# A change to a kernel

A Trainium2 kernel in Tile for eight cores. Each change is traced through the code before it is run; then its result is given, and at the end why.

## The inputs

From the reference program:

~~~python
D_MODEL = 1024
BATCH = 1
SEQ = 512
DEPTH = 1
DEC_BATCH = 1
DEC_SEQ = 1024
PAST_LEN = 128
D_MIX = D_MODEL
A_WIDTH = D_MIX // 2
B_WIDTH = D_MIX - A_WIDTH
CHUNK = 128
A_HEADS = 4
A_HEAD_DIM = A_WIDTH // A_HEADS
POOL_WINDOWS = (2, 4, 8, 16)
B_GROUPS = len(POOL_WINDOWS)
B_GROUP_DIM = B_WIDTH // B_GROUPS
N_GROUPS = 4
EXPERTS_PER_GROUP = 8
N_EXPERTS = N_GROUPS * EXPERTS_PER_GROUP
TOP_K = 2
D_EXPERT = D_MODEL // 2
ROW_BLOCK = 128
N_MOD = 6
LN_EPS = 1e-5
ALPHA = (2.0 * DEPTH) ** 0.25
BETA = (8.0 * DEPTH) ** -0.25
kernel_name = "hybrid_sgu_pool_hmoe_encoder"
_drawn_inputs = setup_float32
def setup_float32(seed: int = 0) -> dict:
    key = jax.random.key(0)
    ks = jax.random.split(key, 26)
    L = DEPTH
    def nrm(k, shape, s):
        return jax.random.normal(k, shape, jnp.float32) * s
    return {
        "x_prompt": nrm(ks[0], (BATCH, SEQ, D_MODEL), 1.0),
        "x_sample": nrm(ks[1], (DEC_BATCH, DEC_SEQ, D_MODEL), 1.0),
        "c_prompt": nrm(ks[2], (BATCH, D_MODEL), 1.0),
        "c_sample": nrm(ks[3], (DEC_BATCH, D_MODEL), 1.0),
        "w_ada": nrm(ks[4], (L, D_MODEL, N_MOD * D_MODEL), D_MODEL ** -0.5),
        "b_ada": nrm(ks[5], (L, N_MOD * D_MODEL), 0.02),
        "w_in": nrm(ks[6], (L, D_MODEL, 2 * A_WIDTH + B_WIDTH), D_MODEL ** -0.5),
        "v_norm_g": 1.0 + nrm(ks[7], (L, A_WIDTH), 0.02),
        "v_norm_b": nrm(ks[8], (L, A_WIDTH), 0.02),
        "w_spatial": nrm(ks[9], (L, A_HEADS, CHUNK, CHUNK), CHUNK ** -0.5),
        "b_spatial": 1.0 + nrm(ks[10], (L, A_HEADS, CHUNK), 0.1),
        "w_pool": nrm(ks[11], (L, B_GROUPS, B_GROUP_DIM, B_GROUP_DIM), B_GROUP_DIM ** -0.5),
        "pool_scale": 1.0 + nrm(ks[12], (L, B_WIDTH), 0.1),
        "w_out": nrm(ks[13], (L, D_MIX, D_MODEL), BETA * D_MIX ** -0.5),
        "ln1_g": 1.0 + nrm(ks[14], (L, D_MODEL), 0.02),
        "ln1_b": nrm(ks[15], (L, D_MODEL), 0.02),
        "w_route_group": nrm(ks[16], (L, D_MODEL, N_GROUPS), D_MODEL ** -0.5),
        "b_route_group": nrm(ks[17], (L, N_GROUPS), 0.01),
        "w_route_expert": nrm(ks[18], (L, D_MODEL, N_EXPERTS), D_MODEL ** -0.5),
        "b_route_expert": nrm(ks[19], (L, N_GROUPS, EXPERTS_PER_GROUP), 0.01),
        "w_gate_up": nrm(ks[20], (L, N_EXPERTS, D_MODEL, 2 * D_EXPERT), D_MODEL ** -0.5),
        "w_down": nrm(ks[21], (L, N_EXPERTS, D_EXPERT, D_MODEL), BETA * D_EXPERT ** -0.5),
        "ln2_g": 1.0 + nrm(ks[22], (L, D_MODEL), 0.02),
        "ln2_b": nrm(ks[23], (L, D_MODEL), 0.02),
    }
def setup_float32(seed=0):
    import zlib
    import numpy as np
    out = dict(_drawn_inputs(seed))
    spreads = {}
    factors = {'v_norm_g': 5.944,
     'v_norm_b': 8.0,
     'b_route_group': 20.694,
     'b_route_expert': 13.566,
     'ln2_g': 7.961,
     'ln2_b': 8.214,
     'b_spatial': 3.036,
     'pool_scale': 2.76}
    for name, (base, spread) in spreads.items():
        noise = np.random.default_rng([zlib.crc32(name.encode()), seed]).standard_normal(out[name].shape)
        drawn = base * np.exp(spread * noise) if base else spread * noise
        out[name] = __import__('jax').numpy.asarray(drawn.astype(out[name].dtype))
    for name, factor in factors.items():
        out[name] = (out[name] * factor).astype(out[name].dtype)
    return out
def setup_inputs():
    return {k: jnp.asarray(v).astype(jnp.bfloat16) for k, v in setup_float32(0).items()}
~~~

## The kernel

This version passes the check below. Parts that the changes do not touch are left out, as marked.

~~~python
import numpy as np
import ml_dtypes
import concourse.bass as bass
from concourse import mybir
from concourse.libnrt import get_dma_mask_from_physical, logical_to_physical_core_id
from concourse.replica_groups import CoreAddress
F32 = mybir.dt.float32
BF = mybir.dt.bfloat16
I32 = mybir.dt.int32
U32 = mybir.dt.uint32
U16 = mybir.dt.uint16
AF = mybir.ActivationFunctionType
OP = mybir.AluOpType
AX = mybir.AxisListType
ALPHA = 2.0 ** 0.25
EPS = 1e-5
GROUPS = [list(range(8))]
ALL = ("core_a", "core_b", "hbm")
WINDOWS = (2, 4, 8, 16)
CAP = 96
WMAX = 384
NPOS = 21
def input_shard_spec():
    return {}
# ... lines 25 to 71 left out
def kernel(tc, ins, outs):
    nc = tc.nc
    PE, ACT, DVE, POOL, SP = nc.tensor, nc.scalar, nc.vector, nc.gpsimd, nc.sync
# ... lines 75 to 85 left out
    recvb = nc.dram_tensor("recvb", [1536, 1024], BF)
    hrecv = nc.dram_tensor("hrecv", [1536, 1024], BF)
# ... lines 88 to 90 left out
    cp = es.enter_context(tc.tile_pool(name="cp", bufs=1))
    pp = es.enter_context(tc.tile_pool(name="pp", bufs=4, space=bass.MemoryType.PSUM))
    pt = es.enter_context(tc.tile_pool(name="pt", bufs=2, space=bass.MemoryType.PSUM))
    pst = es.enter_context(tc.tile_pool(name="pst", bufs=1, space=bass.MemoryType.PSUM))
    def mm(shape=(128, 512), dt=F32, name="mm"):
        return pp.tile(list(shape), dt, tag="mm", name=name)
    def tp(shape, dt, name="tp"):
        return pt.tile(list(shape), dt, tag="tp", name=name)
    def tt(eng, out, a, b, op):
        return eng.tensor_tensor(out=out, in0=a, in1=b, op=op)
    def after(inst, *earlier):
        for e in earlier:
            tc.add_manual_dep(inst.ins, e.ins.name, mybir.DependencyInfo(mybir.DependencyClass.NoSync, mybir.DependencyReason.DATA),
                              reason="queue order")
    def ts(eng, out, a, s1, s2, o0, o1=None):
        if o1 is None:
            return eng.tensor_scalar(out=out, in0=a, scalar1=s1, scalar2=None, op0=o0)
        else:
            return eng.tensor_scalar(out=out, in0=a, scalar1=s1, scalar2=s2, op0=o0, op1=o1)
    pid = nc.sync.partition_id()
    cf = cp.tile([128, 512], F32, name="cf")
    cb = cp.tile([128, 864], BF, name="cb")
    eid = cp.tile([128, 4], F32, name="eid")
    wgu = cp.tile([128, 24, 1024], BF, tag="wgu", name="wgu")
    wdn = cp.tile([128, 12, 1024], BF, name="wdn")
    wgu3 = cp.tile([128, 8, 1024], BF, name="wgu3")
    wdn3 = cp.tile([128, 4, 1024], BF, name="wdn3")
    modT = cp.tile([128, 2, 48], F32, name="modT")
    vecs = cp.tile([128, 24], F32, name="vecs")
    x1s = cp.tile([128, 1024], BF, name="x1s")
    x1p = cp.tile([64, 1024], BF, name="x1p")
    g2s = cp.tile([128, 1024], BF, name="g2s")
    g2p = cp.tile([128, 1024], BF, name="g2p")
    g2v = cp.tile([128, 2, 8], F32, name="g2v")
    wts = cp.tile([128, 2, 2], F32, name="wts")
    gidx = cp.tile([128, 2, 2], I32, name="gidx")
    idb = cb[:, 0:128]
    idf = cf[:, 0:128]
    epsT = cp.tile([128, 2], F32, name="epsT")
    DVE.memset(epsT[:, 0:1], EPS)
    DVE.memset(epsT[:, 1:2], EPS / (ALPHA * ALPHA))
    ebase = cp.tile([128, 4], F32, name="ebase")
    DVE.memset(ebase[:], float(np.e))
    mhalf = cp.tile([128, 2, 1], F32, name="mhalf")
    DVE.memset(mhalf[:], -0.5)
    junk = cp.tile([128, 2], F32, name="junk")
    def warm(k, *earlier):
        ps = mm(name="warm")
        for _ in range(k):
            after(PE.matmul(ps[:], lhsT=cb[:, 256:384], rhs=cb[:, 0:512], start=True, stop=True), *earlier)
    def mod(b, i, kt=None):
        return modT[:, b, 8 * i:8 * i + 8] if kt is None else modT[:, b, 8 * i + kt:8 * i + kt + 1]
    fp_cm = tc.tile_pool(name="fp", bufs=1)
    fp = fp_cm.__enter__()
    crow = fp.tile([16, 128], BF, name="crow")
    wada = wgu3
    bada = fp.tile([1, 768], BF, tag="up", name="bada")
    vrow = fp.tile([24, 128], BF, name="vrow")
# ... lines 149 to 155 left out
    win = cp.tile([128, 8, 1536], BF, tag="big", name="win")
    win_v = ins["w_in"][0].rearrange("(k p) n -> p k n", p=128)
    def load_win(i):
        SP.dma_start(out=win[:, :, 512 * i:512 * i + 512], in_=win_v[:, :, 512 * i:512 * i + 512])
    xA = fp.tile([128, 1024], BF, tag="dg0", name="xA")
    xB = fp.tile([128, 1024], BF, tag="dg1", name="xB")
    xC = fp.tile([32, 1024], BF, name="xC")
# ... lines 163 to 165 left out
    last = pid > 6
    def rng(v, hi):
        return nc.s_assert_within(v, 0, hi, skip_runtime_bounds_check_because="pid < 8 keeps the rows inside the tensor")
# ... lines 169 to 175 left out
    POOL.dma_start(out=vrow[0:4, :], in_=ins["v_norm_g"].rearrange("a (k c) -> (a k) c", c=128))
    POOL.dma_start(out=vrow[4:8, :], in_=ins["pool_scale"].rearrange("a (k c) -> (a k) c", c=128))
    POOL.dma_start(out=vrow[8:16, :], in_=ins["ln1_g"].rearrange("a (k c) -> (a k) c", c=128))
    POOL.dma_start(out=vrow[16:24, :], in_=ins["ln1_b"].rearrange("a (k c) -> (a k) c", c=128))
    POOL.dma_start(out=cf[:], in_=cf_d[:, :])
    wr = fp.tile([128, 8, 36], BF, name="wr")
    br = fp.tile([1, 36], BF, name="br")
    POOL.dma_start(out=br[:, 0:4], in_=ins["b_route_group"][:, :])
    POOL.dma_start(out=br[:, 4:36], in_=ins["b_route_expert"].rearrange("a g e -> a (g e)"))
    vnb = fp.tile([128, 512], BF, tag="vnb", name="vnb")
    bsA = fp.tile([1, 4, 192], BF, tag="bsA", name="bsA")
    POOL.dma_start(out=bsA[:, :, 64:192], in_=ins["b_spatial"][:, :, :])
    bb = fp.tile([128, 1544], BF, tag="bb", name="bb")
    b1 = bb[:, 0:768].rearrange("p (g t) -> p g t", g=4)
    b2 = bb[:, 768:1536].rearrange("p (g t) -> p g t", g=4)
    wsS = fp.tile([128, 4, 128], BF, tag="wsS", name="wsS")
    wsP = fp.tile([64, 4, 128], BF, tag="wsP", name="wsP")
    wpool = fp.tile([128, 4, 128], BF, name="wpool")
    ws_v = ins["w_spatial"][0].rearrange("h q p -> q h p")
    wsq = ws_v[bass.ds(par * 64, 64), :, :]
    def load_expert(j, parts=(0, 1, 2)):
        gu = wgu3[:, 0:8, :] if j == 3 else wgu[:, 8 * j:8 * j + 8, :]
        dn = wdn3[:, 0:4, :] if j == 3 else wdn[:, 4 * j:4 * j + 4, :]
        for q in parts:
            if q < 2:
                SP.dma_start(out=gu[:, 4 * q:4 * q + 4, :],
                             in_=ins["w_gate_up"][0][bass.ds(pid + 8 * j, 1), 512 * q:512 * q + 512, :].rearrange(
                                 "e (k p) n -> p (e k) n", p=128))
            else:
                SP.dma_start(out=dn, in_=ins["w_down"][0][bass.ds(pid + 8 * j, 1)].rearrange("e (k p) n -> p (e k) n", p=128))
    ACT.activation(out=junk[:, 0:1], in_=epsT[:, 0:1], func=AF.Silu)
    silc = fp.tile([16, 128], BF, name="silc")
    s_i = ACT.activation(out=silc[:], in_=crow[:], func=AF.Silu)
    after(ACT.activation(out=junk[:, 1:2], in_=epsT[:, 0:1], func=AF.Gelu_apprx_tanh), s_i)
    ct_ps = tp([128, 16], BF)
    PE.transpose(ct_ps[:], silc[:], idb[0:16, 0:16])
    cT = fp.tile([128, 16], BF, name="cT")
    DVE.tensor_copy(out=cT[:], in_=ct_ps[:])
    cTv = cT[:].rearrange("p (b k) -> p k b", b=2)
    adaS = [fp.tile([2, 256], F32, name="adaS1"), fp.tile([2, 512], F32, name="adaS2")]
    adaR = [fp.tile([32, 128], F32, name="adaR1"), fp.tile([64, 128], F32, name="adaR2")]
    def ada(part):
        c0, c1 = ((0, 256), (256, 768))[part]
        ps = mm((2, c1 - c0))
        PE.matmul(ps[:], lhsT=cb[0:1, 256:258], rhs=bada[:, c0:c1], start=True, stop=False)
        for kt in range(8):
            last_ada = PE.matmul(ps[:], lhsT=cTv[:, kt, :], rhs=wada[:, kt, c0:c1], start=False, stop=(kt == 7))
        DVE.tensor_copy(out=adaS[part][:], in_=ps[:])
        return last_ada
    def ada_send(part):
        with tc.collective(replica_groups=GROUPS, shared_outs=[adaR[part][:]], sems=1) as cc:
            inc = cc.remote_dma_broadcast_einops(
                adaR[part][:], adaS[part][:], remote_sem=cc.sems[0], repeat="R b (k c) -> S (R b k) c",
                sizes={"c": 128, "b": 2, "k": 2 + 2 * part})
            cc.wait_inc(cc.sems[0], inc, acquire=[adaR[part][:]])
    def ada_vectors(part, *earlier):
        k, n, o = ((2, 32, 0), (4, 64, 16))[part]
        m_ps = tp([128, n], F32)
        m_i = PE.transpose(m_ps[:], adaR[part][:], idf[0:n, 0:n])
        after(m_i, *earlier)
        DVE.tensor_copy(out=modT[:, :, o:o + 8 * k].rearrange("p b (r k) -> p r b k", r=8),
                        in_=m_ps[:].rearrange("p (r b k) -> p r b k", r=8, b=2))
        return m_i
    a_i = ada(0)
    wout = cp.tile([128, 8, 1024], BF, tag="wa", name="wout")
# ... lines 241 to 244 left out
        DVE.tensor_copy(out=cell, in_=adaS[0][0:1, 255:256])
# ... lines 246 to 260 left out
    xT = fp.tile([128, 8, 288], BF, tag="xT", name="xT")
    for (src, n, c0) in ((xA, 128, 0), (xB, 128, 160), (xC, 32, 128)):
        ps = mm([128, 8, n], BF, name="xps")
# ... lines 264 to 272 left out
    DVE.tensor_copy(out=vecs[:], in_=v_ps[:])
# ... lines 274 to 276 left out
    sc1 = fp.tile([128, 2, 8], F32, name="sc1")
    ts(DVE, sc1[:], modT[:, :, 8:16], 1.0, None, OP.add)
    hT = fp.tile([128, 8, 288], BF, tag="hT", name="hT")
# ... lines 280 to 286 left out
    def rsqrt(out, var, eps):
        n, k = var.shape[0], var.shape[1]
        tt(POOL, out, var, eps[0:n].unsqueeze(1).to_broadcast([n, k, 1]), OP.add)
        tt(POOL, out, out, mhalf[0:n, 0:k], OP.pow)
    vn = fp.tile([128, 2, 512], BF, name="vn")
    vg = fp.tile([128, 2, 512], F32, tag="vg", name="vg")
    st = fp.tile([128, 2, 6], F32, name="st")
    mv = fp.tile([128, 2, 2], F32, name="mv")
    sd = fp.tile([128, 2, 2], F32, name="sd")
    for t, (c0, c1) in enumerate(((0, 128), (160, 288))):
        ps = mm()
# ... lines 298 to 300 left out
        DVE.bn_stats(out=st[:, t, :], in_=vg[:, t, :])
        DVE.bn_aggr(out=mv[:, t, :], in_=st[:, t, :])
    zp = fp.tile([128, 2, 512], BF, name="zp")
    for t, (c0, c1) in enumerate(((64, 160), (160, 288))):
        ps = mm()
# ... lines 306 to 310 left out
    DVE.tensor_copy(out=wout[0:1, 0, 0:1], in_=adaS[1][0:1, 511:512])
# ... lines 312 to 319 left out
    wsT = fp.tile([128, 4, 192], BF, name="wsT")
    ps = tp([128, 4, 192], BF)
# ... lines 322 to 324 left out
    DVE.tensor_copy(out=wsT[:], in_=ps[:])
    Cc = fp.tile([128, 4, 192], F32, tag="Cc", name="Cc")
    for h2 in range(2):
        ps = mm((128, 2, 192))
# ... lines 329 to 333 left out
    DVE.tensor_copy(out=eid[:], in_=bb[:, 1536:1540])
    up = fp.tile([128, 2, 4, 192], BF, tag="up", name="up")
    uT, plT = up[:, 0], up[:, 1]
    mixT = fp.tile([128, 8, 192], BF, tag="mixT", name="mixT")
    def pool1(g2):
        ps = mm((128, 2, 192))
        for gg in range(2):
            g = 2 * g2 + gg
            PE.matmul(ps[:, gg, :], lhsT=zp[0:96, 0, 128 * g:128 * g + 128], rhs=b1[0:96, g, :], start=True, stop=False)
            PE.matmul(ps[:, gg, 64:192], lhsT=zp[:, 1, 128 * g:128 * g + 128], rhs=b2[:, g, 64:192], start=False, stop=True)
        ACT.copy(out=plT[:, 2 * g2:2 * g2 + 2, :], in_=ps[:])
    def pool2(g2):
        ps = mm((128, 2, 192))
        for gg in range(2):
            g = 2 * g2 + gg
            PE.matmul(ps[:, gg, :], lhsT=wpool[:, g, :], rhs=plT[:, g, :], start=True, stop=True)
        for gg in range(2):
            g = 2 * g2 + gg
            ACT.activation(out=mixT[:, 4 + g, :], in_=ps[:, gg, :], func=AF.Copy, scale=vecs[:, 4 + g:5 + g])
    sgt = []
    def gate1(h2):
        ps = mm((128, 2, 192))
        for hh in range(2):
            h = 2 * h2 + hh
            PE.matmul(ps[:, hh, 0:64], lhsT=vn[:, 0, 128 * h:128 * h + 128], rhs=wsT[:, h, 0:64], start=True, stop=True)
            PE.matmul(ps[:, hh, 64:192], lhsT=vn[:, 1, 128 * h:128 * h + 128], rhs=wsT[:, h, 64:192], start=True, stop=True)
        tmp = fp.tile([128, 2, 192], F32, tag="dg%d" % h2, name="sgt")
        for hh in range(2):
            h = 2 * h2 + hh
            DVE.scalar_tensor_tensor(out=tmp[:, hh, :], in0=ps[:, hh, :], scalar=vecs[:, h:h + 1], in1=Cc[:, h, :],
                                     op0=OP.mult, op1=OP.add)
        sgt.append(tmp)
    def u_mm(m):
        ps = mm((128, 224))
        for kt in range(8):
            u_i = PE.matmul(ps[:], lhsT=win[:, kt, 128 * m:128 * m + 128], rhs=hT[:, kt, 64:288], start=(kt == 0), stop=(kt == 7))
        ACT.activation(out=uT[:, m, 0:64], in_=ps[:, 0:64], func=AF.Gelu_apprx_tanh)
        ACT.activation(out=uT[:, m, 64:192], in_=ps[:, 96:224], func=AF.Gelu_apprx_tanh)
        return u_i
# ... lines 373 to 376 left out
    gA = fp.tile([128, 2, 8], F32, name="gA")
    ts(DVE, gA[:], modT[:, :, 16:24], 1.0 / ALPHA, None, OP.mult)
    AB = fp.tile([128, 2, 2, 8], F32, name="AB")
    sc2 = fp.tile([128, 2, 8], F32, name="sc2")
# ... lines 381 to 384 left out
    wq = fp.tile([128, 2, 8, 37], BF, name="wq")
    wc = fp.tile([128, 2, 8, 36], BF, name="wc")
# ... lines 387 to 399 left out
    late = cp.tile([128, 12, 1024], BF, tag="big", name="late")
# ... lines 401 to 404 left out
    def diag(i, b, slot, eng):
        dg = late[:, slot, :].rearrange("p (k c) -> p k c", c=128)
        src = AB[:, i, b] if i < 2 else g2v[:, b, :]
        return tt(eng, dg, idb.unsqueeze(1).to_broadcast([128, 8, 128]),
           src.unsqueeze(2).to_broadcast([128, 8, 128]), OP.mult)
    def rows(i, b, slot, *earlier):
        n = 128 if b or i == 2 else 64
        dst = ((Ar, Br, (g2p, g2s))[i])[b]
        for hf in range(2):
            ps = mm()
            PE.matmul(ps[0:n, :], lhsT=cb[:, 256:256 + n], rhs=late[:, slot, 512 * hf:512 * hf + 512], start=True, stop=True)
            if i == 2 and hf:
                DVE.tensor_copy(out=dst[0:n, 512:1024], in_=ps[0:n, :])
            else:
                after(ACT.copy(out=dst[0:n, 512 * hf:512 * hf + 512], in_=ps[0:n, :]), *earlier)
    for (i, b, slot, eng) in ((0, 1, 0, POOL), (1, 1, 1, POOL), (0, 0, 8, POOL), (1, 0, 9, POOL)):
        diag(i, b, slot, eng)
    csb = fp.tile([128, 2, 72], F32, name="csb")
    for b in range(2):
        ps = mm((128, 72))
        for kt in range(8):
            PE.matmul(ps[:, 0:36], lhsT=cb[:, 256:384], rhs=wq[:, b, kt, 0:36], start=(kt == 0), stop=(kt == 7))
        for kt in range(8):
            PE.matmul(ps[:, 36:72], lhsT=cb[:, 256:384], rhs=wc[:, b, kt, :], start=(kt == 0), stop=False)
        PE.matmul(ps[:, 36:72], lhsT=cb[0:1, 256:384], rhs=br[:, :], start=False, stop=True)
        DVE.tensor_copy(out=csb[:, b, :], in_=ps[:])
    yT = fp.tile([128, 8, 192], BF, tag="hT", name="yT")
    sq = fp.tile([128, 8, 192], BF, tag="sq", name="sq")
    lgp = [pst.tile([128, 256], F32, tag="lgP", name="lgP"), pst.tile([128, 256], F32, tag="lgS", name="lgS")]
    tiles = ((1, 64, 192), (0, 0, 64))
    def stats(m):
        for b, c0, c1 in tiles:
            PE.matmul(lgp[b][0:c1 - c0, 0:37], lhsT=yT[:, m, c0:c1], rhs=wq[:, b, m, :], start=(m == 0), stop=(m == 7))
    for m in range(8):
        ps = mm((128, 192))
        order = [4, 5, 6, 7, 0, 1, 2, 3]
        for i, kt in enumerate(order):
# ... lines 442 to 452 left out
    for b, c0, c1 in tiles:
        for m in range(8):
            l_i = PE.matmul(lgp[b][0:c1 - c0, 37:38], lhsT=sq[:, m, c0:c1], rhs=cb[:, 384:385], start=(m == 0), stop=(m == 7))
    nat = []
    for (n, c0) in ((128, 64), (64, 0)):
        ps = tp([n, 1024], BF)
        for kt in range(8):
            after(PE.transpose(ps[:, 128 * kt:128 * kt + 128], yT[:, kt, c0:c0 + n], idb), l_i)
        nat.append(ps)
    lg = cp.tile([128, 2, 40], F32, name="lg")
    sv = fp.tile([128, 2, 4], F32, name="sv")
    DVE.memset(lg[64:128, 1, :], 0.0)
    DVE.memset(sv[64:128, 1, :], 1.0)
    for t, n in enumerate((128, 64)):
        DVE.tensor_copy(out=lg[0:n, t, 0:38], in_=lgp[1 - t][0:n, 0:38])
    tt(DVE, sv[:, :, 0:1], lg[:, :, 36:37], lg[:, :, 36:37], OP.mult)
    tt(DVE, sv[:, :, 0:1], lg[:, :, 37:38], sv[:, :, 0:1], OP.subtract)
    ts(DVE, sv[:, :, 0:1], sv[:, :, 0:1], 0.0, None, OP.max)
    ACT.activation(out=sv[:, :, 1], in_=sv[:, :, 0], func=AF.Sqrt, bias=epsT[:, 1:2])
    DVE.reciprocal(out=sv[:, :, 1], in_=sv[:, :, 1])
# ... lines 473 to 481 left out
        DVE.scalar_tensor_tensor(out=lg[0:n, t, 0:36], in0=csb[0:n, b, 0:36], scalar=sv[0:n, t, 2:3], in1=lg[0:n, t, 0:36],
                                 op0=OP.mult, op1=OP.add)
        DVE.scalar_tensor_tensor(out=lg[0:n, t, 0:36], in0=lg[0:n, t, 0:36], scalar=sv[0:n, t, 1:2], in1=csb[0:n, b, 36:72],
                                 op0=OP.mult, op1=OP.add)
    gm = cp.tile([128, 2, 1], F32, name="gm")
    gs = fp.tile([128, 2, 4], F32, name="gs")
    m1 = fp.tile([128, 2, 1], F32, name="m1")
    DVE.tensor_reduce(out=gm[:], in_=lg[:, :, 0:4], axis=AX.X, op=OP.max)
    tt(DVE, gs[:], lg[:, :, 0:4], gm[:].to_broadcast([128, 2, 4]), OP.is_equal)
    tt(DVE, gs[:], gs[:], cf[:, 277:281].unsqueeze(1).to_broadcast([128, 2, 4]), OP.mult)
    DVE.tensor_reduce(out=m1[:], in_=gs[:], axis=AX.X, op=OP.max)
    tt(DVE, gs[:], gs[:], m1[:].to_broadcast([128, 2, 4]), OP.is_equal)
    ts(DVE, gs[:], gs[:], -1.0, 1e30, OP.add, OP.mult)
    el = fp.tile([128, 2, 4, 8], F32, name="el")
    tt(DVE, el[:], lg[:, :, 4:36].rearrange("p t (g e) -> p t g e", g=4),
       gs[:].unsqueeze(3).to_broadcast([128, 2, 4, 8]), OP.add)
    mx = cp.tile([128, 2, 8], F32, name="mx")
    ix = cp.tile([128, 2, 8], U32, name="ix")
    rt = fp.tile([128, 2, 2], F32, name="rt")
# ... lines 501 to 503 left out
        DVE.max(out=mx[:, t, :], in_=e_t)
        DVE.max_index(out=ix[:, t, :], in_max=mx[:, t, :], in_values=e_t)
    DVE.tensor_copy(out=rt[:, 0, :], in_=ix[:, 0, 0:2])
    rt_i = DVE.tensor_copy(out=rt[0:64, 1, :], in_=ix[0:64, 1, 0:2])
    ps = tp([4, 128], F32)
    PE.transpose(ps[:], rt[:].rearrange("p t v -> p (t v)"), idf)
    rtT = fp.tile([4, 128], F32, tag="wsS", name="rtT")
    rtT_i = DVE.tensor_copy(out=rtT[:], in_=ps[:])
    rtR = fp.tile([32, 128], F32, name="rtR")
# ... lines 513 to 518 left out
    after(DVE.tensor_copy(out=h2n[1][0:1, 0:1], in_=h2n[0][0:1, 0:1]), h_i)
    tt(POOL, h2n[1], xn[1], Ar[0], OP.mult)
    h_i = tt(POOL, h2n[1], h2n[1], Br[0], OP.add)
    ge = cp.tile([128, 2, 4], F32, name="ge")
    den = cp.tile([128, 2, 2], F32, name="den")
# ... lines 524 to 536 left out
    ps = tp([128, 32], F32)
    PE.transpose(ps[:], rtR[:], idf[0:32, 0:32])
    info = cp.tile([128, 32], F32, name="info")
    DVE.tensor_copy(out=info[:], in_=ps[:])
    M12 = fp.tile([128, 32, 4], F32, name="M12")
    tt(DVE, M12[:], info[:].unsqueeze(2).to_broadcast([128, 32, 4]), eid[:].unsqueeze(1).to_broadcast([128, 32, 4]), OP.is_equal)
    Mb = fp.tile([128, 4, 16], BF, name="Mb")
# ... lines 544 to 546 left out
    Cu = fp.tile([128, 4, 16], BF, name="Cu")
    Cf = Cu[:].rearrange("p j t -> p (j t)")
    DVE.tensor_tensor_scan(out=Cf, data0=cf[:, 136:200], data1=Mf, initial=0.0, op0=OP.mult, op1=OP.add)
# ... lines 550 to 555 left out
    ovc = fp.tile([128, 4, 9], F32, name="ovc")
    xt = fp.tile([128, 4], F32, name="xt")
    xi = cp.tile([128, 4], F32, name="xi")
    dj = fp.tile([128, 4], F32, name="dj")
    tt(DVE, ovc[:], nps[:].unsqueeze(2).to_broadcast([128, 4, 9]), cf[:, 268:277].unsqueeze(1).to_broadcast([128, 4, 9]), OP.is_gt)
    DVE.tensor_reduce(out=xt[:], in_=ovc[:], axis=AX.X, op=OP.add)
    DVE.tensor_tensor_scan(out=xi[:], data0=cf[:, 137:141], data1=xt[:], initial=0.0, op0=OP.mult, op1=OP.add)
    tt(DVE, dj[:], xi[:], xt[:], OP.subtract)
    DVE.scalar_tensor_tensor(out=dj[:], in0=dj[:], scalar=128.0, in1=cf[:, 264:268], op0=OP.mult, op1=OP.add)
    ad = fp.tile([128, 2, 4, 16], F32, tag="Cc", name="ad")
    tt(DVE, ad[:, 0], rkv, cf[:, 200:264].rearrange("p (j t) -> p j t", t=16), OP.add)
    DVE.scalar_tensor_tensor(out=ad[:, 1], in0=rkv, scalar=float(WMAX), in1=dj[:].unsqueeze(2).to_broadcast([128, 4, 16]),
                             op0=OP.is_ge, op1=OP.mult)
    tt(DVE, ad[:, 0], ad[:, 0], ad[:, 1], OP.add)
    tt(DVE, ad[:, 0], ad[:, 0], Mb[:], OP.mult)
    tk = fp.tile([128, 16], F32, name="tk")
    DVE.tensor_reduce(out=tk[:], in_=ad[:, 0].rearrange("p j t -> p t j"), axis=AX.X, op=OP.add)
    posi = fp.tile([128, 3, 16], I32, name="posi")
    posb = fp.tile([128, 2, 16], BF, name="posb")
    ts(DVE, posi[:, 2, :], tk[:], -1.0, None, OP.add)
    DVE.tensor_scalar(out=posi[:, 0, :], in0=posi[:, 2, :], scalar1=127, scalar2=None, op0=OP.bitwise_and)
    DVE.tensor_scalar(out=posi[:, 1, :], in0=posi[:, 2, :], scalar1=7, scalar2=None, op0=OP.arith_shift_right)
    DVE.tensor_copy(out=posb[:], in_=posi[:, 0:2, :])
    iob = cb[:, 512:640]
    ohs = late[:, 8:10, :].rearrange("p a (b c) -> p (a b) c", c=128)
    ohb = fp.tile([128, 16, NPOS], BF, tag="bb", name="ohb")
    tt(DVE, ohb[:], iob[:, 0:NPOS].unsqueeze(1).to_broadcast([128, 16, NPOS]),
       posb[:, 1, :].unsqueeze(2).to_broadcast([128, 16, NPOS]), OP.is_equal)
    DVE.tensor_copy(out=tk[:], in_=posi[:, 0, :])
    Mc = fp.tile([128, 16], BF, name="Mc")
    with nc.allow_low_precision("counts up to 4"):
        DVE.tensor_reduce(out=Mc[:], in_=Mb[:].rearrange("p j t -> p t j"), axis=AX.X, op=OP.add)
# ... lines 588 to 591 left out
    vals = fp.tile([128, 16, 3], BF, name="vals")
    POOL.tensor_copy(out=vals[:], in_=cb[:, 768:816].rearrange("p (t v) -> p t v", v=3))
    ts(DVE, vals[:, :, 2], rk2[:], 1.0, None, OP.add)
    R2 = fp.tile([128, 16, 3, NPOS], BF, tag="vg", name="R2")
# ... lines 596 to 613 left out
    rq = cp.tile([128, 4, NPOS], F32, name="rq")
    DVE.tensor_copy(out=rq[:, 0:3, :], in_=rp[:])
    warm(13, rp_last)
    gidf = cp.tile([128, NPOS], F32, name="gidf")
    tokx = cp.tile([128, NPOS], I32, name="tokx")
    tt(DVE, tokx[:], rq[:, 0, :], rq[:, 1, :], OP.add)
    tt(DVE, gidf[:], rq[:, 0, :], rq[:, 1, :], OP.add)
    xr8 = cp.tile([128, 8, 1024], BF, tag="wa", name="xr8")
    xslot = [xr8[:, p, :] for p in range(8)] + [late[:, p, :] for p in (0, 1, 5, 7)]
    def gather(idx_ap, src, xr, *earlier):
        g_i = POOL.indirect_dma_start(out=xr, out_offset=None, in_=src[:, :],
                                in_offset=bass.IndirectOffsetOnAxis(ap=idx_ap.bitcast(U32), axis=0),
                                bounds_check=1535, oob_is_err=False)
        after(g_i, *earlier)
        return xr
    xrs = [gather(tokx[:, p:p + 1], hrecv, xslot[p]) for p in range(9)]
    c_i = POOL.tensor_copy(out=wgu[0:1, 16, 0:1], in_=xr8[0:1, 5, 0:1])
    POOL.tensor_copy(out=wgu[0:1, 20, 0:1], in_=xr8[0:1, 5, 0:1])
    xrs += [gather(tokx[:, p:p + 1], hrecv, xslot[p], c_i) for p in range(9, 12)]
    POOL.tensor_copy(out=wgu3[0:1, 0, 0:1], in_=xr8[0:1, 7, 0:1])
    POOL.tensor_copy(out=ln1r[0:1, :, 0], in_=xr8[0:1, 6:8, 0])
    gate_i = POOL.tensor_copy(out=ln2r[0:1, :, 0], in_=xr8[0:1, 6:8, 0])
    wf = cp.tile([1, 4, 5], F32, name="wf")
    njs = cp.tile([1, 4], F32, name="njs")
    DVE.scalar_tensor_tensor(out=njs[:], in0=gidf[0:1, 0:4], scalar=0.0, in1=nps[0:1, :], op0=OP.mult, op1=OP.add)
# ... lines 639 to 643 left out
    wid = cp.tile([1, 4, 5], I32, name="wid")
    DVE.tensor_copy(out=wid[:], in_=wf[:])
    rsum = cp.tile([128, NPOS], F32, name="rsum")
    neg = cp.tile([128, NPOS], F32, name="neg")
# ... lines 648 to 658 left out
    ridx = cp.tile([128, NPOS], I32, name="ridx")
# ... lines 660 to 666 left out
    novf = cp.tile([1, 10], F32, name="novf")
    novc = cp.tile([1, 9, 3], F32, name="novc")
    tt(DVE, novc[:], cf[0:1, 281:290].unsqueeze(2).to_broadcast([1, 9, 3]),
       xi[0:1, 0:3].unsqueeze(1).to_broadcast([1, 9, 3]), OP.is_ge)
    DVE.tensor_reduce(out=novf[:, 1:10], in_=novc[:], axis=AX.X, op=OP.add)
    DVE.tensor_copy(out=novf[:, 0:1], in_=xi[0:1, 3:4])
    novi = cp.tile([1, 10], I32, name="novi")
    DVE.tensor_copy(out=novi[:], in_=novf[:])
    fp_cm.__exit__(None, None, None)
    bp = es.enter_context(tc.tile_pool(name="bp", bufs=1))
    ET = mybir.EngineType
    ENGS = [ET.PE, ET.Activation, ET.DVE]
    gi = bp.tile([128, 2, 2], I32, name="gi")
    gf = bp.tile([128, 2, 2], F32, name="gf")
    eqo = bp.tile([128, 2, 2, 8], F32, name="eqo")
    Mo = bp.tile([128, 2, 8], BF, name="Mo")
    rko = bp.tile([128, 2, 2, 1], F32, name="rko")
    gidp = bp.tile([128, 1], I32, name="gidp")
    wtp = bp.tile([128, 1], F32, name="wtp")
    c7 = bp.tile([128, 32], I32, name="c7")
    c7f = bp.tile([128, 32], F32, name="c7f")
    vld = bp.tile([128, 32], BF, name="vld")
    c8 = bp.tile([128, 32, 8], BF, name="c8")
    cnt = bp.tile([1, 8, 8], F32, name="cnt")
    cmx = bp.tile([1, 1], F32, name="cmx")
    cmi = bp.tile([1, 1], I32, name="cmi")
    def widths(j, *earlier):
        loads, vals = nc.values_load_multi_w_load_instructions(
            wid[0:1, j, :], engines=ENGS, min_val=1, max_val=512,
            skip_runtime_bounds_check_because="computed with max 1, min 384 and as 1 or 512")
        if earlier:
            after(loads[2], *earlier)
        rng_ = lambda v, hi: nc.s_assert_within(v, 1, hi, skip_runtime_bounds_check_because="computed within these bounds")
        w, d1, d2, t1, t2 = (rng_(v, hi) for v, hi in zip(vals, (WMAX, 512, 512, 128, 128)))
        regs = []
        for eng in (PE, ACT, DVE):
            shp = {"w": [(1, w)], "d1": [(1, d1)], "d2": [(1, d2)]}
            if eng is PE:
                shp.update({"t1": [(1, t1)], "t2": [(1, t2)]})
            else:
                for b, t in ((1, t1), (2, t2)):
                    shp["s%d" % b] = [(128, 4), (1, t)]
                    shp["x%d" % b] = [(384, 4), (1, t)]
            rs = {k: eng.shape_register(7 * j + i) for i, k in enumerate(shp)}
            ks = list(shp)
            for part in ((ks[:4], ks[4:]) if eng is PE else (ks[:3], ks[3:])):
                eng.move_shape([rs[k] for k in part], [shp[k] for k in part])
            regs.append(rs)
        return regs
    shapes = [widths(j) for j in range(2)]
    class Block:
        def __init__(self, xr, rows, gu_w, dn_w, sh):
            self.xr, self.rows, self.gu_w, self.dn_w, self.sh = xr, rows, gu_w, dn_w, sh
            self.n = len(xr)
        def sz(self, ap, e, i):
            return ap if self.sh is None or i not in self.sh[e] else ap.shape_from_register(self.sh[e][i])
    def b_tr(blk, *earlier):
        blk.xg = bp.tile([128, 8, 384], BF, tag="xg", bufs=2, name="xg")
        for b in range(blk.n):
            xps = (tp([128, 4, 128], BF), pst.tile([128, 4, 128], BF, tag=("lgP", "lgS")[ntr[0] % 2], name="xps"))
            ntr[0] += 1
            for kt in (0, 4, 1, 5, 2, 6, 3, 7):
                after(PE.matmul(blk.sz(xps[kt // 4][:, kt % 4, :], 0, "t%d" % b), lhsT=blk.xr[b][:, 128 * kt:128 * kt + 128],
                                rhs=blk.sz(idb, 0, "t%d" % b), start=True, stop=True, is_transpose=True), *earlier)
            for e, eng, k0 in ((1, ACT, 0), (2, DVE, 4)):
                dst, src = blk.xg[:, k0:k0 + 4, 128 * b:128 * b + 128], xps[k0 // 4][:]
                dst, src = blk.sz(dst, e, "x%d" % b), blk.sz(src, e, "s%d" % b)
                if eng is DVE:
                    DVE.tensor_copy(out=dst, in_=src)
                elif blk.sh is None or b == 0:
                    ACT.copy(out=dst, in_=src)
                else:
                    ACT.activation(out=dst, in_=src, func=AF.Copy)
    def b_gu(blk, middle=None):
        W = 128 * blk.n
        su = sus[nblk[0] % 2]
        nblk[0] += 1
        blk.aT = bp.tile([128, 4, 384], BF, tag="aT", bufs=2, name="aT")
        for m in range(4):
            gps, ups = mm((128, W), name="gps"), mm((128, W), name="ups")
            for o, ps in ((0, gps), (512, ups)):
                for kt in range(8):
                    blk.mm = PE.matmul(blk.sz(ps[:], 0, "w"), lhsT=blk.gu_w(kt, o + 128 * m), rhs=blk.sz(blk.xg[:, kt, 0:W], 0, "w"),
                              start=(kt == 0), stop=(kt == 7))
            ACT.activation(out=blk.sz(su[:, 0, m, 0:W], 1, "w"), in_=blk.sz(gps[:], 1, "w"), func=AF.Silu)
            DVE.tensor_copy(out=blk.sz(su[:, 1, m, 0:W], 2, "w"), in_=blk.sz(ups[:], 2, "w"))
            blk.mul = tt(DVE, blk.aT[:, m, 0:W], su[:, 0, m, 0:W], su[:, 1, m, 0:W], OP.mult)
            if m == 1 and middle is not None:
                middle()
    def b_dn(blk):
        for b in reversed(range(blk.n)):
            yb = ybs[nyb[0] % 6]
            nyb[0] += 1
            for hf in range(2):
                ps = mm(name="yps")
                for k in range(4):
                    PE.matmul(blk.sz(ps[:], 0, "d%d" % b), lhsT=blk.aT[:, k, 128 * b:128 * b + 128],
                              rhs=blk.sz(blk.dn_w(k, 512 * hf), 0, "d%d" % b), start=(k == 0), stop=(k == 3))
                if hf == 0:
                    ACT.activation(out=blk.sz(yb[:, 0:512], 1, "d%d" % b), in_=blk.sz(ps[:], 1, "d%d" % b), func=AF.Copy)
                else:
                    blk.last = DVE.tensor_copy(out=blk.sz(yb[:, 512:1024], 2, "d%d" % b), in_=blk.sz(ps[:], 2, "d%d" % b))
            sc = POOL.indirect_dma_start(out=sendb[:, :], out_offset=bass.IndirectOffsetOnAxis(ap=blk.rows[b].bitcast(U32), axis=0),
                                         in_=yb[:], in_offset=None, bounds_check=1535, oob_is_err=False)
            if blk.sh is not None:
                for prev in scs:
                    tc.declare_no_dep(sc.ins, prev.ins, reason="return rows of distinct slots are distinct")
                scs.append(sc)
    sus, ybs, nyb, nblk, scs, ntr = [], [], [0], [0], [], [0]
    for i in range(2):
        su = bp.tile([128, 2, 4, 384], BF, name="su%d" % i)
        if i == 0:
            after(ACT.activation(out=su[:, 0], in_=cb[:, 256:257].unsqueeze(2).to_broadcast([128, 4, 384]), func=AF.Copy, scale=0.0), silu_i)
            after(DVE.memset(su[:, 1].rearrange("p b c -> p (b c)").bitcast(F32), 0.0), ridx_i)
        else:
            after(POOL.memset(su[:].rearrange("p a b c -> p (a b c)").bitcast(F32), 0.0), gate_i)
        sus.append(su)
    for i in range(6):
        yb = bp.tile([128, 1024], BF, name="yb%d" % i)
        fence = POOL.memset(yb[:].bitcast(F32), 0.0)
        after(fence, gate_i)
        ybs.append(yb)
    dgw = bp.tile([128, 2, 128], BF, name="dgw")
    dgp = bp.tile([128, 64], BF, name="dgp")
    ts(DVE, g2v[:], modT[:, :, 40:48], 1.0 / ALPHA, None, OP.mult)
    for b, slot in ((0, 4), (1, 6)):
        after(diag(2, b, slot, POOL), fence)
    def static_block(j):
        return Block(xrs[3 * j:3 * j + 3], [ridx[:, p:p + 1] for p in range(3 * j, 3 * j + 3)],
                     lambda kt, c: (wgu3[:, kt, c:c + 128] if j == 3 else wgu[:, 8 * j + kt, c:c + 128]),
                     lambda k, c: (wdn3[:, k, c:c + 512] if j == 3 else wdn[:, 4 * j + k, c:c + 512]), shapes[j])
    blocks = []
    def own_a():
        after(DVE.tensor_reduce(out=den[:, :, 0:1], in_=ge[:], axis=AX.X, op=OP.add), blocks[0].mul)
        after(ts(DVE, wts[:, :, 0:1], den[:, :, 1:2], 1.0, None, OP.add), blocks[0].mul)
        tt(DVE, wts[:, :, 0:1], wts[:, :, 0:1], den[:, :, 0:1], OP.mult)
        DVE.reciprocal(out=wts[:, :, 0:1], in_=wts[:, :, 0:1])
        tt(DVE, wts[:, :, 1:2], wts[:, :, 0:1], den[:, :, 1:2], OP.mult)
        after(DVE.tensor_copy(out=gi[:], in_=ix[:, :, 0:2]), blocks[0].mul)
        DVE.tensor_scalar(out=gi[:], in0=gi[:], scalar1=7, scalar2=None, op0=OP.bitwise_and)
        DVE.tensor_copy(out=gf[:], in_=gi[:])
        tt(DVE, eqo[:], gf[:].unsqueeze(3).to_broadcast([128, 2, 2, 8]),
           cf[:, 128:136].unsqueeze(1).unsqueeze(1).to_broadcast([128, 2, 2, 8]), OP.is_equal)
        tt(DVE, Mo[:], eqo[:, :, 0, :], eqo[:, :, 1, :], OP.add)
        after(DVE.tensor_copy(out=c7f[:], in_=info[:]), blocks[0].mul)
        ts(DVE, vld[:], c7f[:], 64.0, None, OP.is_lt)
        DVE.tensor_copy(out=c7[:], in_=c7f[:])
        DVE.tensor_scalar(out=c7[:], in0=c7[:], scalar1=7, scalar2=None, op0=OP.bitwise_and)
        DVE.tensor_copy(out=c7f[:], in_=c7[:])
        tt(DVE, c8[:], c7f[:].unsqueeze(2).to_broadcast([128, 32, 8]), cf[:, 128:136].unsqueeze(1).to_broadcast([128, 32, 8]), OP.is_equal)
        tt(DVE, c8[:], c8[:], vld[:].unsqueeze(2).to_broadcast([128, 32, 8]), OP.mult)
        for v in range(2):
            after(tt(POOL, dgw[:, v, :], idb, wts[:, 0, v:v + 1].to_broadcast([128, 128]), OP.mult), fence)
    def own_b():
        ps = tp([128, 2, 8], F32)
        PE.matmul(ps[:, 0, :], lhsT=cb[:, 128:256], rhs=Mo[:, 0, :], start=True, stop=True)
        PE.matmul(ps[:, 1, :], lhsT=cb[:, 128:256], rhs=Mo[:, 1, :], start=True, stop=False)
        PE.matmul(ps[:, 1, :], lhsT=cb[:, 256:384], rhs=Mo[:, 0, :], start=False, stop=True)
        tt(DVE, eqo[:], eqo[:], ps[:].unsqueeze(2).to_broadcast([128, 2, 2, 8]), OP.mult)
        DVE.tensor_reduce(out=rko[:], in_=eqo[:], axis=AX.X, op=OP.add)
        ro = rko[:].rearrange("p t v a -> p t (v a)")
        ts(DVE, gf[:], gf[:], float(CAP), None, OP.mult)
        tt(DVE, gf[:], gf[:], ro, OP.add)
        ts(DVE, ro, ro, float(CAP), float(8 * CAP - CAP), OP.is_ge, OP.mult)
        tt(DVE, gf[:], gf[:], ro, OP.add)
        DVE.tensor_copy(out=gidx[:], in_=gf[:])
        for v in range(2):
            SP.dma_start(out=gidp[64 * v:64 * v + 64, :], in_=gidx[0:64, 1, v:v + 1])
            SP.dma_start(out=wtp[64 * v:64 * v + 64, :], in_=wts[0:64, 1, v:v + 1])
        cn = mm((1, 256))
        PE.matmul(cn[:], lhsT=cb[:, 256:257], rhs=c8[:].rearrange("p a b -> p (a b)"), start=True, stop=True)
        DVE.tensor_reduce(out=cnt[:], in_=cn[:].rearrange("p (r v c) -> p r c v", r=8, v=4), axis=AX.X, op=OP.add)
        DVE.tensor_reduce(out=cmx[:], in_=cnt[:].rearrange("p a b -> p (a b)"), axis=AX.X, op=OP.max)
        DVE.tensor_copy(out=cmi[:], in_=cmx[:])
    def next_tr(j):
        if j < 4:
            if j >= 2:
                shapes.append(widths(j, blocks[j - 2].mul))
            blocks.append(static_block(j))
            b_tr(blocks[j], *[b.mm for b in blocks[-2:-1]])
    next_tr(0)
    b_gu(blocks[0], lambda: next_tr(1))
    nov = nc.values_load(novi[0:1, 0:1], min_val=0, max_val=9)
    hcopy = nc.dram_tensor("hcopy", [1536, 1024], BF)
    with tc.If(nov > 0):
        SP.dma_start(out=hcopy[:, :], in_=hrecv[:, :])
    own_a()
    b_gu(blocks[1], lambda: next_tr(2))
    own_b()
    b_dn(blocks[0])
    b_dn(blocks[1])
    b_gu(blocks[2], lambda: next_tr(3))
    b_gu(blocks[3])
    big = nc.values_load(cmi[0:1, 0:1], min_val=0, max_val=192)
    b_dn(blocks[2])
    after(tt(DVE, dgp[:], idb[:, 0:64], idb[:, 64:128], OP.add), blocks[3].mul)
    tt(DVE, dgp[:], dgp[:], wtp[:].to_broadcast([128, 64]), OP.mult)
    b_dn(blocks[3])
    with tc.For_i(0, nov, 1) as b:
        e = nc.values_load(novi[0:1, bass.ds(b + 1, 1)], engines=[mybir.EngineType.SP], min_val=0, max_val=3)
        ib = bp.tile([128, 1], I32, name="ib")
        rb = bp.tile([128, 1], I32, name="rb")
        DVE.tensor_copy(out=ib[:], in_=tokx[:, bass.ds(b + 12, 1)])
        DVE.tensor_copy(out=rb[:], in_=ridx[:, bass.ds(b + 12, 1)])
        SP.dma_start(out=wgu3[:], in_=ins["w_gate_up"][0][bass.ds(e * 8 + pid, 1)].rearrange("e (k p) n -> p (e k) n", p=128))
        SP.dma_start(out=wdn3[:], in_=ins["w_down"][0][bass.ds(e * 8 + pid, 1)].rearrange("e (k p) n -> p (e k) n", p=128))
        xl = bp.tile([128, 1024], BF, name="xl")
        blk = Block([gather(ib[:], hcopy, xl[:])], [rb[:]], lambda kt, c: wgu3[:, kt, c:c + 128],
                    lambda k, c: wdn3[:, k, c:c + 512], None)
        b_tr(blk)
        b_gu(blk)
        b_dn(blk)
    fin_t = cp.tile([128, 16640], BF, tag="wgu", name="fin")
    fin = fin_t[:, 0:16384].rearrange("p (q r f) -> p q r f", q=2, r=8)
# ... lines 881 to 884 left out
    def give_back(lo, hi, sem):
        inc = cc.remote_dma_broadcast_einops(
            recvb[lo:hi, :], sendb[lo:hi, :], remote_sem=sem, rearrange="R (S a) c -> S (R a) c", sizes={"a": CAP})
        cc.wait_inc(sem, inc, acquire=[recvb[lo:hi, :]])
    give_back(0, 8 * CAP, cc.sems[5])
    with tc.If(big > CAP):
        give_back(8 * CAP, 16 * CAP, cc.sems[7])
    lo8 = cp.tile([128, 8, 1024], BF, tag="wa", name="lo8")
    outS = bp.tile([128, 1024], BF, name="outS")
    outP = bp.tile([64, 1024], BF, name="outP")
    for t, dst, n in ((1, x1p, 64), (0, x1s, 128)):
        for k in range(2):
            after(tt(DVE, dst[:], (xn[t], dst[:])[k], ln1r[0:n, k, :], (OP.mult, OP.add)[k]), blocks[3].last)
    rows(2, 0, 4)
    rows(2, 1, 6)
    warm(20)
    work = ((1, 64, x1p, outP), (0, 128, x1s, outS))
    gathers = ((gidp[:, 0:1], 4), (gidx[:, 0, 0:1], 0), (gidx[:, 0, 1:2], 1))
    for idx, slot in gathers:
        POOL.indirect_dma_start(out=lo8[:, slot, :], out_offset=None, in_=recvb[:, :],
                                in_offset=bass.IndirectOffsetOnAxis(ap=idx.bitcast(U32), axis=0),
                                bounds_check=1535, oob_is_err=False)
    ACT.activation(out=junk[:, 0:1], in_=lo8[:, 4, 0:1], func=AF.Sqrt, scale=0.0, bias=epsT[:, 0:1])
    s2 = bp.tile([128, 2, 2, 6], F32, name="s2")
    m2 = bp.tile([128, 2, 4], F32, name="m2")
    pairs = {t: [mm(), mm()] for t in (1, 0)}
    for (t, n, x1, dst) in work:
        for hf in range(2):
            PE.matmul(pairs[t][hf][0:n, :], lhsT=idb[0:n, 0:n], rhs=x1[:, 512 * hf:512 * hf + 512], start=True, stop=False)
    def add_y(t, n, slot, g2, w, stop):
        y = lo8[:, slot, :]
        inst = tt(DVE, y, y, g2[:], OP.mult)
        for hf in range(2):
            PE.matmul(pairs[t][hf][0:n, :], lhsT=w, rhs=lo8[:, slot, 512 * hf:512 * hf + 512], start=False, stop=stop)
        return inst
    def bn(t, n, hf):
        return DVE.bn_stats(out=s2[0:n, t, hf, :], in_=pairs[t][hf][0:n, :])
    def aggr(t, n):
        inst = DVE.bn_aggr(out=m2[0:n, t, 0:2], in_=s2[0:n, t, :, :].rearrange("p a b -> p (a b)"))
        ACT.activation(out=m2[0:n, t, 3:4], in_=m2[0:n, t, 1:2], func=AF.Sqrt, bias=epsT[0:n, 1:2])
        return inst
    def recip(t, n):
        return DVE.reciprocal(out=m2[0:n, t, 3:4], in_=m2[0:n, t, 3:4])
    def scale(t, n):
        inst = DVE.scalar_tensor_tensor(out=m2[0:n, t, 2:3], in0=m2[0:n, t, 0:1], scalar=-1.0, in1=m2[0:n, t, 3:4],
                                 op0=OP.mult, op1=OP.mult)
        for hf in range(2):
            ACT.activation(out=lo8[0:n, 4 * t + 2, 512 * hf:512 * hf + 512], in_=pairs[t][hf][0:n, :], func=AF.Identity,
                           scale=m2[0:n, t, 3:4], bias=m2[0:n, t, 2:3])
        return inst
    def gain(t, n, dst, hf, k):
        h = slice(512 * hf, 512 * hf + 512)
        nf = lo8[0:n, 4 * t + 2, h]
        return tt(DVE, dst[:, h] if k else nf, nf, ln2r[0:n, k, h], (OP.mult, OP.add)[k])
    steps = [lambda: add_y(1, 64, 4, g2p, dgp[:], True), lambda: add_y(0, 128, 0, g2s, dgw[:, 0, :], False),
             lambda: bn(1, 64, 0), lambda: bn(1, 64, 1), lambda: aggr(1, 64),
# ... lines 941 to 971 left out
~~~

## The check

Each version is built for the chip and then run in the instruction-level simulator with its race detector on. The run must end, and the outputs must be finite and agree with the reference within bounds. A version can fail by a data race, a semaphore race, a deadlock, NaN or inf, wrong values, a read of memory that it has not written, or a refusal by the build. The simulator fills memory that was never written with NaN and refuses most reads of bytes that still belong to an earlier tile. Tile gives a tile its slot at its first write; tiles of one tag take their slots in the order in which the code first writes them, while other ready work may be reordered; a deadlock over slots is found when the kernel is built. The race detector takes semaphore waits and drains, with what follows from them, as order. Queue order serves between TensorE's matmuls and transposes, except in the row-tile case below; on another engine it does not order a compute instruction's write after an earlier compute instruction's read, whatever the distance. It also counts as data races, when nothing orders them, two engines on one PSUM bank and 32-partition quadrant, reads included; two matmuls from different row tiles of one tiling mode into one bank and quadrant; and two Pool instructions in which different Q7 cores both read or both write the same 16 partitions, the cores being counted from each operand's start partition. A wait on an engine's compute instruction covers its earlier compute instructions. Most reads of SBUF or PSUM bytes last written under another tensor's name are refused, padding included.

## Change 1, to the kernel above

~~~diff
--- before.py
+++ after.py
@@ -430,7 +430,7 @@
         DVE.tensor_copy(out=csb[:, b, :], in_=ps[:])
     yT = fp.tile([128, 8, 192], BF, tag="hT", name="yT")
     sq = fp.tile([128, 8, 192], BF, tag="sq", name="sq")
-    lgp = [pst.tile([128, 256], F32, tag="lgP", name="lgP"), pst.tile([128, 256], F32, tag="lgS", name="lgS")]
+    lgp = [pst.tile([128, 512], F32, tag="lgP", name="lgP"), pst.tile([128, 512], F32, tag="lgS", name="lgS")]
     tiles = ((1, 64, 192), (0, 0, 64))
     def stats(m):
         for b, c0, c1 in tiles:
@@ -720,9 +720,10 @@
             self.n = len(xr)
         def sz(self, ap, e, i):
             return ap if self.sh is None or i not in self.sh[e] else ap.shape_from_register(self.sh[e][i])
-    def b_tr(blk, *earlier):
-        blk.xg = bp.tile([128, 8, 384], BF, tag="xg", bufs=2, name="xg")
-        for b in range(blk.n):
+    def b_tr(blk, parts=None, earlier=()):
+        if parts is None or 0 in parts:
+            blk.xg = bp.tile([128, 8, 384], BF, tag="xg", bufs=2, name="xg")
+        for b in range(blk.n) if parts is None else parts:
             xps = (tp([128, 4, 128], BF), pst.tile([128, 4, 128], BF, tag=("lgP", "lgS")[ntr[0] % 2], name="xps"))
             ntr[0] += 1
             for kt in (0, 4, 1, 5, 2, 6, 3, 7):
@@ -751,23 +752,30 @@
             ACT.activation(out=blk.sz(su[:, 0, m, 0:W], 1, "w"), in_=blk.sz(gps[:], 1, "w"), func=AF.Silu)
             DVE.tensor_copy(out=blk.sz(su[:, 1, m, 0:W], 2, "w"), in_=blk.sz(ups[:], 2, "w"))
             blk.mul = tt(DVE, blk.aT[:, m, 0:W], su[:, 0, m, 0:W], su[:, 1, m, 0:W], OP.mult)
-            if m == 1 and middle is not None:
-                middle()
-    def b_dn(blk):
+            if m < 3 and middle is not None:
+                middle(m, blk.mm)
+    def b_dn(blk, middle=None):
         for b in reversed(range(blk.n)):
-            yb = ybs[nyb[0] % 6]
+            yb = ybs[nyb[0] % 12]
             nyb[0] += 1
             for hf in range(2):
-                ps = mm(name="yps")
+                if blk.sh is None or b == 0:
+                    ps = mm(name="yps")
+                elif b == 1:
+                    ps = pst.tile([128, 512], F32, tag=("lgP", "lgS")[hf], name="yps")
+                else:
+                    ps = tp([128, 512], F32, name="yps")
                 for k in range(4):
-                    PE.matmul(blk.sz(ps[:], 0, "d%d" % b), lhsT=blk.aT[:, k, 128 * b:128 * b + 128],
+                    blk.mm = PE.matmul(blk.sz(ps[:], 0, "d%d" % b), lhsT=blk.aT[:, k, 128 * b:128 * b + 128],
                               rhs=blk.sz(blk.dn_w(k, 512 * hf), 0, "d%d" % b), start=(k == 0), stop=(k == 3))
                 if hf == 0:
                     ACT.activation(out=blk.sz(yb[:, 0:512], 1, "d%d" % b), in_=blk.sz(ps[:], 1, "d%d" % b), func=AF.Copy)
                 else:
                     blk.last = DVE.tensor_copy(out=blk.sz(yb[:, 512:1024], 2, "d%d" % b), in_=blk.sz(ps[:], 2, "d%d" % b))
+            if middle is not None:
+                middle(blk.n - 1 - b, blk.mm)
             sc = POOL.indirect_dma_start(out=sendb[:, :], out_offset=bass.IndirectOffsetOnAxis(ap=blk.rows[b].bitcast(U32), axis=0),
-                                         in_=yb[:], in_offset=None, bounds_check=1535, oob_is_err=False)
+                                         in_=yb, in_offset=None, bounds_check=1535, oob_is_err=False)
             if blk.sh is not None:
                 for prev in scs:
                     tc.declare_no_dep(sc.ins, prev.ins, reason="return rows of distinct slots are distinct")
@@ -781,11 +789,8 @@
         else:
             after(POOL.memset(su[:].rearrange("p a b c -> p (a b c)").bitcast(F32), 0.0), gate_i)
         sus.append(su)
-    for i in range(6):
-        yb = bp.tile([128, 1024], BF, name="yb%d" % i)
-        fence = POOL.memset(yb[:].bitcast(F32), 0.0)
-        after(fence, gate_i)
-        ybs.append(yb)
+    fence = gate_i
+    ybs = [wgu[:, i, :] for i in range(12)]
     dgw = bp.tile([128, 2, 128], BF, name="dgw")
     dgp = bp.tile([128, 64], BF, name="dgp")
     ts(DVE, g2v[:], modT[:, :, 40:48], 1.0 / ALPHA, None, OP.mult)
@@ -838,30 +843,29 @@
         DVE.tensor_reduce(out=cnt[:], in_=cn[:].rearrange("p (r v c) -> p r c v", r=8, v=4), axis=AX.X, op=OP.add)
         DVE.tensor_reduce(out=cmx[:], in_=cnt[:].rearrange("p a b -> p (a b)"), axis=AX.X, op=OP.max)
         DVE.tensor_copy(out=cmi[:], in_=cmx[:])
-    def next_tr(j):
-        if j < 4:
+    def next_tr(j, b, earlier):
+        if b == 0:
             if j >= 2:
                 shapes.append(widths(j, blocks[j - 2].mul))
             blocks.append(static_block(j))
-            b_tr(blocks[j], *[b.mm for b in blocks[-2:-1]])
-    next_tr(0)
-    b_gu(blocks[0], lambda: next_tr(1))
+        b_tr(blocks[j], (b,), (earlier,))
+    blocks.append(static_block(0))
+    b_tr(blocks[0])
+    b_gu(blocks[0], lambda b, e: next_tr(1, b, e))
     nov = nc.values_load(novi[0:1, 0:1], min_val=0, max_val=9)
     hcopy = nc.dram_tensor("hcopy", [1536, 1024], BF)
     with tc.If(nov > 0):
         SP.dma_start(out=hcopy[:, :], in_=hrecv[:, :])
     own_a()
-    b_gu(blocks[1], lambda: next_tr(2))
+    b_gu(blocks[1], lambda b, e: next_tr(2, b, e))
+    b_dn(blocks[0])
+    b_dn(blocks[1], lambda b, e: next_tr(3, b, e))
+    b_gu(blocks[2])
+    b_gu(blocks[3])
+    b_dn(blocks[2])
+    b_dn(blocks[3])
     own_b()
-    b_dn(blocks[0])
-    b_dn(blocks[1])
-    b_gu(blocks[2], lambda: next_tr(3))
-    b_gu(blocks[3])
     big = nc.values_load(cmi[0:1, 0:1], min_val=0, max_val=192)
-    b_dn(blocks[2])
-    after(tt(DVE, dgp[:], idb[:, 0:64], idb[:, 64:128], OP.add), blocks[3].mul)
-    tt(DVE, dgp[:], dgp[:], wtp[:].to_broadcast([128, 64]), OP.mult)
-    b_dn(blocks[3])
     with tc.For_i(0, nov, 1) as b:
         e = nc.values_load(novi[0:1, bass.ds(b + 1, 1)], engines=[mybir.EngineType.SP], min_val=0, max_val=3)
         ib = bp.tile([128, 1], I32, name="ib")
@@ -895,6 +899,8 @@
     for t, dst, n in ((1, x1p, 64), (0, x1s, 128)):
         for k in range(2):
             after(tt(DVE, dst[:], (xn[t], dst[:])[k], ln1r[0:n, k, :], (OP.mult, OP.add)[k]), blocks[3].last)
+    after(tt(DVE, dgp[:], idb[:, 0:64], idb[:, 64:128], OP.add), blocks[3].last)
+    tt(DVE, dgp[:], dgp[:], wtp[:].to_broadcast([128, 64]), OP.mult)
     rows(2, 0, 4)
     rows(2, 1, 6)
     warm(20)
~~~

### Trace

1. The hunks in order.
   - `lgp` tiles grow from 256 to 512 F32, in pool `pst`, tags `lgP` and `lgS`.
   - `b_tr` takes `parts` and makes `xg` only at part 0.
   - `b_gu` calls `middle(m, blk.mm)` for m = 0, 1, 2.
   - `b_dn` uses 12 `yb` slots, takes `yps` from `mm` (b = 0), `pst` (b = 1) or `tp` (b = 2), keeps `blk.mm`, may call `middle`, and scatters with `in_=yb`.
   - The six `yb` tiles and their memsets go; `fence = gate_i`; `ybs` becomes `wgu[:, 0..11, :]`.
   - `next_tr` works per part; block 3's transposes move into `b_dn(blocks[1], ...)`; `own_b`, `big` and `dgp` move later.

2. PSUM space. A `[128, 512]` F32 tile is 2048 B per partition, which is one bank. `pp` has 4 slots, `pt` has 2 and `pst` has two tags of 1, so 8 banks. A `tp([128, 512], F32)` is also 2048 B, equal to the existing `tp([n, 1024], BF)`. Nothing exceeds a bank, and each matmul has at most 512 output columns, as the Trainium skill's PSUM page requires.

3. Are the `yb` slots free when written? `nyb` runs 0–2 for block 0, 3–5 for block 1, 6–8 for block 2 and 9–11 for block 3.
   - Slots 0–7 hold expert 0's gate-up weights, read by `wgu[:, 8 * j + kt, c:c + 128]` in `b_gu(blocks[0])`.
   - Slots 8–11 are expert 1's kt 0–3, read in `b_gu(blocks[1])`.
   - Both calls stand before `b_dn(blocks[0])`, the first writer. Block 2 reads slots 16–23 only.
   The writes by ACT and DVE are to the same tile `wgu`, so the read-then-write order is tracked by tile access and becomes a semaphore wait.

4. The old memset gave zeros to columns left unwritten when `d1` or `d2` is 1. The scatter now reads all of `yb`. Who writes the rest? The expert loads write every column of slots 0–11, under the name `wgu`. No NaN and no foreign name appears. Could these weight bytes reach `sendb` rows that count? A 1 in `d` stands for an empty slot; the filling of `wid` and `ridx` is partly left out, so the out-of-range rows for such a slot cannot be seen. The old zeros would have been written to the same rows, so a live row would have been overwritten wrongly either way. A non-empty slot has d = 512 and both halves are written over all 128 partitions.

5. Operand legality. `yb` is `[128, 1024]` with contiguous rows inside `wgu`; partitions come from dim 0. The `gather` destinations `xr8[:, p, :]` have the same form on the SBUF side. ACT and DVE write BF into SBUF, and `blk.sz(yb[:, 0:512], ...)` shapes it with (1, d), which covers the row from its first column. Legal.

6. The overflow loop: `nyb` is 12, so slot 0 is taken. Block 0's scatter read that slot; the loop's ACT and DVE writes come later on the same tile and wait for that DMA. Later trips reuse slot 0 behind the loop's back-edge barrier. `blk.sh` is None, so `yps` is `mm` and no dependence is waived.

7. `fin_t` takes tag `wgu`. Its slot now opens after the last scatter, and after the loop, rather than after block 2's matmuls. Can a cycle form? Scatters need `yb` and `ridx`, neither of which comes from the closing collective, whose `give_back` already reads `sendb` after the scatters. Lines 881 to 884 are left out. In the printed lines nothing before the scatters waits on `fin`.

8. Slot order in `tp` and `pst`. `ntr` runs 0–2, 3–5, 6–8, 9–11. For block 1's down pass:
   - b = 2 takes two `tp` slots, then part 0 of block 3 takes one `tp` and `lgS` (9).
   - b = 1 takes `lgP`, `lgS`; then part 1 takes one `tp` and `lgP` (10).
   - b = 0 takes two `mm`; then part 2 takes one `tp` and `lgS` (11).
   Does any holder wait on a later taker? Each `yps` is drained by ACT or DVE into `yb`, each `xps` into `xg`. Part 0 needs gather 9, which stands on Pool before every scatter and waits only for `c_i`, itself needing gather 5. No cycle.

9. `xg` has two slots. Block 1 takes the second during `b_gu(blocks[0])`. Block 2 reuses block 0's during `b_gu(blocks[1])`, after block 0's last gate-up matmul. Block 3 reuses block 1's during `b_dn(blocks[1])`, after `b_gu(blocks[1])`. The edges `after(transpose, earlier)` point to matmuls already traced, for example part 2 after the m = 2 up-projection. `aT` keeps its order: blocks 2 and 3 allocate after both down passes 0 and 1. Closed.

10. Do the three calls make all parts once? m = 0, 1, 2 give b = 0, 1, 2; in `b_dn`, `blk.n - 1 - b` gives 0, 1, 2 for b = 2, 1, 0. `widths(j)` runs at part 0 only, with j = 2 and 3, so `shapes[j]` exists when `static_block(j)` reads it. Register numbers `7 * j + i` stay the same.

11. Bank collisions. For b = 1 ACT drains `lgP` and DVE drains `lgS`; for b = 2 the two `tp` banks are distinct. The next tile in a bank waits for the former one's release. All products use start=True at k = 0 or for each transpose, so no old partial sum remains. All operands span 128 rows, so no row-tile pair arises.

12. The removed Pool memsets carried `fence`. It now names `gate_i`, a real Pool instruction, so `diag` for slots 4 and 6 and the `dgw` products keep a legal queue edge; their data order comes from tile tracking. Core splits are not shifted: the operands start at partition 0.

13. `own_b` after the down passes of blocks 0 to 3: `eqo`, `gf`, `Mo`, `c8` come from `own_a`, in persistent tiles. `gidx`, `gidp`, `wtp`, `cmi` are written there. `big` is loaded after `cmi`; `dgp` multiplies by `wtp` after its DMAs are traced; `add_y` and the gathers come later still. No read precedes its writer. `dgp`'s two SBUF inputs both start at partition 0.

14. Weighing: no step yields a fault. The riskiest new access is the `yb` write into `wgu[:, 0..11, :]`, closed by `b_gu(blocks[1], ...)` standing before `b_dn(blocks[0])` on the tracked tile; the slot hand-over to `fin` is next. The forecast is that the version passes.

Verdict before the run: it passes the check (chance of passing: 77 in 100).

### Result

The version passed the check.

## Why change 1 passed

A near version read memory that it had not written, or went out of bounds:

~~~text
concourse.bass_interp.WorkerFailure: Worker process crashed during simulation: 1 (exit code 1), 2 (exit code 1), 3 (exit code 1), 4 (exit code 1), 5 (exit code 1), 6 (exit code 1), 7 (exit code 1), 8 (exit code 1)
Worker 1 raised RuntimeError: Attempt to read data for sbuf tensor wtp_984 (id: 120) accessed memory that's potentially conflicting with
- up_394 (line 335, id: 59)
(The other workers' errors are in this exception's `raised`, and on stderr.)
~~~

From that version to this one:

~~~diff
--- before.py
+++ after.py
@@ -864,6 +864,4 @@
     b_gu(blocks[3])
     b_dn(blocks[2])
-    after(tt(DVE, dgp[:], idb[:, 0:64], idb[:, 64:128], OP.add), blocks[3].mul)
-    tt(DVE, dgp[:], dgp[:], wtp[:].to_broadcast([128, 64]), OP.mult)
     b_dn(blocks[3])
     own_b()
@@ -902,4 +900,6 @@
         for k in range(2):
             after(tt(DVE, dst[:], (xn[t], dst[:])[k], ln1r[0:n, k, :], (OP.mult, OP.add)[k]), blocks[3].last)
+    after(tt(DVE, dgp[:], idb[:, 0:64], idb[:, 64:128], OP.add), blocks[3].last)
+    tt(DVE, dgp[:], dgp[:], wtp[:].to_broadcast([128, 64]), OP.mult)
     rows(2, 0, 4)
     rows(2, 1, 6)
~~~

The easiest place to break is the prompt half's weights. `dgp` is multiplied by `wtp[:]`, and `wtp` gets its only bytes from `SP.dma_start(out=wtp[64 * v:64 * v + 64, :], ...)` inside `own_b`. The change moves `own_b()` behind `b_dn(blocks[3])`, so every reader of what it writes must follow it. Here the two `dgp` lines stand after the `x1p`/`x1s` loop, just before `rows(2, 0, 4)`, hence after `own_b()`. The read of `wtp` therefore comes after its two writing DMAs in the code, and Tile makes it wait for them.

The near version left both lines between `b_dn(blocks[2])` and `b_dn(blocks[3])`, before `own_b()`. Its message says a read of `wtp_984` met bytes potentially conflicting with `up_394`. `up` belongs to pool `fp`, closed before `bp`, the pool of `wtp`, opens. The multiply into `dgp` is the only printed read of `wtp`, and the repair moves only it and the `dgp` line before it, so it is the refused read.

The deciding rule comes from the check's text and the message: most reads of SBUF or PSUM bytes last written under another tile's name are refused, and the multiply's read of `wtp` is one of them. Tile orders a read after writes the code has already made; a write placed later cannot supply it. The other new accesses hold too: `wgu[:, 0..11, :]` is rewritten only after `b_gu(blocks[0], ...)` and `b_gu(blocks[1], ...)`.

On a chip. No chip run of this version is shown, and a pass in the simulator leaves that open.

The trace in hindsight. The forecast was right. Step 13 decided it: "`dgp` multiplies by `wtp` after its DMAs are traced" is the point on which the near version fails.

Step 8 is false in "waits only for `c_i`": gather 9 also reads `tokx[:, 9:10]` and `hrecv`, and overwrites `late` slot 1, which `diag` filled earlier. These come before the scatters, so its conclusion about a cycle stands.

The slot, bank and `ntr` counts recount correctly: 4 + 2 + 2 banks, `yb` slots 0 to 11, `ntr` 9 to 11 for block 3.

Step 4's meaning of a width of 1 and step 7's `fin` hand-over rested partly on left-out lines; the pass shows only that neither led to a fault in this run. Step 4's "old zeros" hold for blocks 0 and 1 alone: six `yb` tiles served twelve uses, so in blocks 2 and 3 the unwritten columns could hold rows of an earlier block. The verdict does not turn on this.

To carry over. When a helper that fills small tiles is moved later in a kernel, list every tile it writes and check that each reader, such as a multiply left between other calls, still stands after it in the code.
